# A change to a kernel

A Trainium2 kernel in raw Bass. Each change is traced through the code before it is run; then its result is given, and at the end why.

## The inputs

From the reference program:

~~~python
D_MODEL = 1024
BATCH = 1
SEQ = 1024
DEPTH = 1
MEM_LEN = 256
HEAD_DIM = 64
SWA_HEADS = 8
SWA_KV_HEADS = 2
WINDOW = 128
BLOCK = 128
N_BUCKETS = 32
MAX_DISTANCE = 128
GLA_HEADS = 4
GLA_DK = 32
GLA_DV = 64
GLA_RANK = 16
GLA_TAU = 16.0
GLA_CHUNK = 32
MEM_HEADS = 4
D_FF = 2816
EPS = 1e-6
SWA_Q_W = SWA_HEADS * HEAD_DIM
SWA_KV_W = SWA_KV_HEADS * HEAD_DIM
GLA_QK_W = GLA_HEADS * GLA_DK
GLA_V_W = GLA_HEADS * GLA_DV
MEM_Q_W = MEM_HEADS * HEAD_DIM
MIX_W = SWA_Q_W + GLA_V_W + MEM_Q_W
IN_SIZES = (SWA_Q_W, SWA_KV_W, SWA_KV_W, GLA_QK_W, GLA_QK_W, GLA_V_W, GLA_V_W, GLA_RANK, MEM_Q_W)
IN_W = SWA_Q_W + 2 * SWA_KV_W + 2 * GLA_QK_W + 2 * GLA_V_W + GLA_RANK + MEM_Q_W
kernel_name = "hymba_swa_sink_gla_memxattn_macaron"
_drawn_inputs = setup_inputs
def setup_inputs(seed: int = 0) -> dict:
    key = jax.random.key(seed)
    ks = jax.random.split(key, 24)
    L, D = DEPTH, D_MODEL
    return {
        "x": _normal(ks[0], (BATCH, SEQ, D), 1.0),
        "mem": _normal(ks[1], (BATCH, MEM_LEN, D), 1.0),
        "ffn1_norm": _gain(ks[2], (L, D)),
        "ffn1_w_gate": _normal(ks[3], (L, D, D_FF), D ** -0.5),
        "ffn1_w_up": _normal(ks[4], (L, D, D_FF), D ** -0.5),
        "ffn1_w_down": _normal(ks[5], (L, D_FF, D), D_FF ** -0.5),
        "mix_norm": _gain(ks[6], (L, D)),
        "mem_norm": _gain(ks[7], (L, D)),
        "w_in": _normal(ks[8], (L, D, IN_W), D ** -0.5),
        "w_mem_kv": _normal(ks[9], (L, D, 2 * MEM_Q_W), D ** -0.5),
        "swa_q_norm": _gain(ks[10], (L, HEAD_DIM)),
        "swa_k_norm": _gain(ks[11], (L, HEAD_DIM)),
        "swa_sinks": _normal(ks[12], (L, SWA_HEADS), 0.5),
        "rel_bias": _normal(ks[13], (N_BUCKETS, SWA_HEADS), 0.2),
        "gla_w_gate_up": _normal(ks[14], (L, GLA_RANK, GLA_QK_W), GLA_RANK ** -0.5),
        "gla_b_gate": _normal(ks[15], (L, GLA_QK_W), 0.01),
        "gla_out_norm": _gain(ks[16], (L, GLA_DV)),
        "mem_q_norm": _gain(ks[17], (L, HEAD_DIM)),
        "mem_k_norm": _gain(ks[18], (L, HEAD_DIM)),
        "w_out": _normal(ks[19], (L, MIX_W, D), MIX_W ** -0.5),
        "ffn2_norm": _gain(ks[20], (L, D)),
        "ffn2_w_gate": _normal(ks[21], (L, D, D_FF), D ** -0.5),
        "ffn2_w_up": _normal(ks[22], (L, D, D_FF), D ** -0.5),
        "ffn2_w_down": _normal(ks[23], (L, D_FF, D), D_FF ** -0.5),
    }
def setup_inputs(seed=0):
    import zlib
    import numpy as np
    out = dict(_drawn_inputs(seed))
    spreads = {}
    factors = {'mem_norm': 8.0,
     'swa_q_norm': 8.0,
     'swa_k_norm': 8.0,
     'swa_sinks': 64.0,
     'rel_bias': 13.095,
     'gla_b_gate': 43.909,
     'gla_out_norm': 11.306,
     'mem_q_norm': 8.0,
     'mem_k_norm': 8.0,
     'ffn2_norm': 3.103}
    for name, (base, spread) in spreads.items():
        noise = np.random.default_rng([zlib.crc32(name.encode()), seed]).standard_normal(out[name].shape)
        drawn = base * np.exp(spread * noise) if base else spread * noise
        out[name] = __import__('jax').numpy.asarray(drawn.astype(out[name].dtype))
    for name, factor in factors.items():
        out[name] = (out[name] * factor).astype(out[name].dtype)
    return out
~~~

## The kernel

This version passes the check below. Parts that the changes do not touch are left out, as marked.

~~~python
from contextlib import ExitStack
import itertools
import numpy as np
import concourse.bass as bass
from concourse import mybir
F32 = mybir.dt.float32
F32R = mybir.dt.float32r
U8 = mybir.dt.uint8
ALU = mybir.AluOpType
ACT = mybir.ActivationFunctionType
AX = mybir.AxisListType
P = 128
D = 1024
T = 1024
KT = D // P
HALF = 512
NHALF = T // HALF
F = 2816
PAIRS = F // (2 * P)
KK = KT // 2
KB = 1024
# ... lines 22 to 24 left out
HEAD = 64
SWA_HEADS = 8
# ... lines 27 to 30 left out
GLA_DK, GLA_DV, GLA_RANK, GLA_TAU = 32, 64, 16, 16.0
# ... lines 32 to 45 left out
def split_product(nc, out, w_hi, w_lo, x_hi, x_lo, first, last, resumed=False):
# ... lines 47 to 49 left out
def build(nc, x_in, mem_in, w_gate1, w_up1, w_down1, w_proj, w_mem, w_out, w_gate2, w_up2, w_down2, gains_in,
# ... lines 51 to 53 left out
    with ctx:
        sb = lambda name, shape, dt=F32: ctx.enter_context(nc.sbuf_tensor(name, shape, dt))
        sem = lambda name: ctx.enter_context(nc.semaphore(name))
        def phase(*tensors):
            with ExitStack() as stack:
                return [stack.enter_context(nc.sbuf_tensor(name, shape, dt)) for name, shape, dt in tensors]
        ident = sb("ident", [P, P])
        ones = sb("ones", [P, P])
        head_ones_raw = phase(("head_ones_raw", [P, P], F32))[0]
        head_ones = sb("head_ones", [P, P], F32R)
        eps = sb("eps", [P, 1])
# ... lines 65 to 75 left out
        def place(at, *tensors):
            skip = [(f"skip{next(places)}", [P, at // 4], F32)] if at else []
            return phase(*skip, *tensors)[len(skip):]
        xT, hT_hi, hT_lo = place(0, ("xT", [P, KT, T], F32), ("hT_hi", [P, KT, T], F32R), ("hT_lo", [P, KT, T], F32R))
# ... lines 80 to 84 left out
        glu, rstd = place(196 * KB, ("glu", [P, NHALF, HALF], F32), ("rstd", [P, T], F32))
# ... lines 86 to 88 left out
        x_dram = nc.dram_tensor("x_dram", (D, T), F32, kind="Internal").ap()
# ... lines 90 to 113 left out
        squares = {0: place(128 * KB, ("squares0", [P, KT, HALF], F32))[0],
# ... lines 115 to 125 left out
        p_hi, p_lo = place(120 * KB, ("p_hi", [P, 3, D], F32R), ("p_lo", [P, 3, D], F32R))
        p_raw = place(184 * KB, ("p_raw", [P, 3, D], F32))[0]
        (PT1, spans, Pg1, A_T0, A_T1, decays, edges, k_hat_tok, state, span_end, chunk_decay, row_max, shift, sink_shift,
         sink_exp, row_sum, row_inv) = place(
            120 * KB,
# ... lines 131 to 137 left out
        square_hi = place(180 * KB, ("square_hi", [P, 2, HALF], F32R))[0]
        square_lo = place(196 * KB, ("square_lo", [P, 2, HALF], F32R))[0]
        bias, Pg0 = place(184 * KB, ("bias", [P, SWA_HEADS, 2 * P], F32), ("Pg0", [P, 4, 2 * P], F32))
        P_of = [Pg0[:], Pg1[:], rstd[:].rearrange("p (h k) -> p h k", h=4)]
        PT = (glu, PT1, glu)
        ps = ctx.enter_context(nc.psum_tensor("ps", [P, 8, HALF], F32))
        BANK_X, BANK_Y, BANK_BIAS, BANK_WARM, BANK_NORM = (0, 2), (1, 3), 4, 5, 6
# ... lines 145 to 149 left out
        gains_scaled, masks_ready = sem("gains_scaled"), sem("masks_ready")
        mem_landed, bias_stored, bias_landed = sem("mem_landed"), sem("bias_stored"), sem("bias_landed")
        gains_landed, rel_bias_landed = sem("gains_landed"), sem("rel_bias_landed")
        bias_row_summed, bias_row_ready = sem("bias_row_summed"), sem("bias_row_ready")
        p_landed = [sem(f"p_landed{i}") for i in range(3)]
        p_hi_ready = sem("p_hi_ready")
        p_ready = sem("p_ready")
        (tok_summed, proj_ready, proj_taken, mem_hi_ready, mem_lo_ready, mem_split, mem_summed, mem_rooted, mem_normed, gate_ready,
         gate_biased, gate_min, gate_log, gate_summed, pool_product, diag_summed, diag_taken, head_squared, head_summed,
         head_rooted, head_normed, out_gate_tanh, out_gate_ready, out_added, gla_gated, gla_hi_ready, gla_lo_ready, state_cleared,
         head_inverted) = [sem(n) for n in (
            "tok_summed proj_ready proj_taken mem_hi_ready mem_lo_ready mem_split mem_summed mem_rooted mem_normed gate_ready "
# ... lines 162 to 164 left out
        scored, probs_ready, inverted, scaled, turned, pt_ready, values_done, shifted, sums_ready = [sem(n) for n in (
            "scored probs_ready inverted scaled turned pt_ready values_done shifted sums_ready").split()]
        (biased, swa_hi_ready, swa_lo_ready, mem_y_hi_ready, mem_y_lo_ready, spans_landed, span_summed, decay_ready, q_gated,
         k_gated, edge_ready, diag_set, level_ready, level_taken, k_hat_turned, k_hat_copied, kv_ready, state_ready,
         state_spread, o_ready, o_copied) = [sem(n) for n in (
# ... lines 170 to 172 left out
        const_landed = sem("const_landed")
        const_set = sem("const_set")
        x_landed = [sem(f"x_landed{i}") for i in range(8)]
# ... lines 176 to 182 stand in the diff
        squared = sem("squared")
        sumsq_added = sem("sumsq_added")
        norm_summed = sem("norm_summed")
        norm_rooted = sem("norm_rooted")
# ... lines 187 to 192 stand in the diff
        w_summed, op_hi, op_ready = sem("w_summed"), sem("op_hi"), sem("op_ready")
        wd_summed = {n: sem(f"wd_summed{n}") for n in ("S1", "S2", "S3", "S4")}
        prod_done, copied, added, silued, acted, act_t = [sem(n) for n in "prod_done copied added silued acted act_t".split()]
        act_stored = {r: sem(f"act_stored{r}") for r in PARTS}
        wd_landed = {q: [sem(f"wd_landed{q}_{c}") for c in range(3)] for q in ("11", "12", "21", "22")}
# ... lines 198 to 205 stand in the diff
        def lower(t, l):
            s = P >> (l + 1)
            return t.rearrange("p (a u c) -> p a u c", u=2, c=s)[:, :, 0, :]
# ... lines 209 to 214 left out
        class Base:
            def __init__(self, f):
                self.pair = f * PAIRS
                self.part = f * len(HEAD_PARTS) * KK
# ... lines 219 to 245 left out
        def part_count(f, r, j):
            return Base(f).part + HEAD_PARTS.index(r) * KK + j + 1
        def scaled_x(f, m, h):
            r = (("T1", "T4"), ("T3", "B22"))[h][m // KK]
            return part_raw(f, r, m % KK)
# ... lines 251 to 257 left out
        def prep_scale(dve, f, m):
            x_in_place(dve, f, 0, m)
            nc.vector.tensor_scalar(scaled_x(f, m, 0), part(xT, m, 0), gains[:, 2 * f, m:m + 1], None, ALU.mult
                                    ).then_inc(x_scaled, 1)
# ... lines 262 to 270 stand in the diff
            else:
                x_in_place(dve, f, h, m)
                ins = nc.vector.scalar_tensor_tensor(out=at, in0=part(xT, m, h), scalar=gains[:, 2 * f, m:m + 1], in1=by,
# ... lines 274 to 295 left out
        def part_source(f, r, j):
            return part_raw(f, {"B11": "T1", "B21": "T4", "B12": "T3", "T1": "T2", "T2": "B22"}.get(r, r), j)
        def split_hi(act, f, r, j):
            if r[0] == "B":
                act.wait_ge(x_normed, x_normed_count(f, int(r[2]) - 1, j + KK * (int(r[1]) - 1)))
            else:
                act.wait_ge(part_added[r], f * KK + j + 1)
            if r in (("T3", "T4"), ("T2", "T3"))[f]:
                act.wait_ge(prod_done, Base(f).head_prod + HEAD_PARTS.index("B12") * 4 + 4)
            nc.scalar.activation(part_hi_of(f, r, j), part_source(f, r, j), ACT.Copy).then_inc(part_hi, 1)
        def split_lo(dve, f, r, j):
            dve.wait_ge(part_hi, part_count(f, r, j))
            if r == "T2":
                dve.wait_ge(part_ready, part_count(f, "T1", j))
# ... lines 310 to 316 stand in the diff
            return ring8[:] if u == RING else ring[:, (u + RING - 1) % RING, :, :]
        def head_op_hi(act, f, u):
            q, x = UNITS[u]
            act.wait_ge(w_landed[x][q], 16 * (Base(f).pair + 1))
            if u == RING and f == 1:
                act.wait_ge(norm_summed, 3 * NHALF)
            nc.scalar.activation(unit_slot(u)[:, 0, :], w_of(x, q), ACT.Copy).then_inc(op_hi, 1)
# ... lines 324 to 330 left out
        def head_tensor(pe, f):
            b = Base(f)
            for part_i, r in enumerate(HEAD_PARTS[:4]):
                h = int(r[2]) - 1
                units = list(range(4 * (int(r[1]) - 1), 4 * int(r[1])))
                if f == 0 and r == "B11":
                    pe.wait_ge(op_ready, b.head_op + 2)
                    for k in range(KK):
                        pe.wait_ge(part_ready, part_count(f, r, k))
                        kc = slice(k * P, (k + 1) * P)
                        for u in units[:2]:
                            mm = split_product(nc, ps[:, pair_bank(h, 0, u), :], unit_slot(u)[:, 0, kc],
                                               unit_slot(u)[:, 1, kc], part_hi_of(f, r, k), part_lo_of(f, r, k),
# ... lines 344 to 349 stand in the diff
                    pe.wait_ge(op_ready, b.head_op + u + 1)
                    first = u % 4 == 0
                    if f == 1 and u == 2:
                        pe.wait_ge(out_added, 2 * KT)
                    for k in range(KK):
                        if first:
                            pe.wait_ge(part_ready, part_count(f, r, k))
                        kc = slice(k * P, (k + 1) * P)
                        mm = split_product(nc, ps[:, pair_bank(h, int(q[0]) - 1, x), :], unit_slot(u)[:, 0, kc],
# ... lines 359 to 364 stand in the diff
            b = Base(f)
            act.wait_ge(prod_done, b.head_prod + 8 * h + 5 + 2 * a)
# ... lines 367 to 373 stand in the diff
            dve.wait_ge(silued, 4 * b.pair + 2 * h + a + 1)
            dve.wait_ge(prod_done, b.head_prod + 8 * h + 6 + 2 * a)
            wait(dve, act_t, 4 * b.pair)
            for name in ("B11", "B21", "B22"):
                wait(dve, act_stored[name], 16 * b.pair)
            nc.vector.tensor_tensor(out_[:], ps[:, pair_bank(h, a, 1), :], at[:], ALU.mult).then_inc(acted, 1)
        def w_source(f, x, q, i, later):
            rows = slice(0, PAIRS * P) if q[0] == "1" else slice(PAIRS * P, F)
            half = slice(0, HALF) if q[1] == "1" else slice(HALF, D)
            return ffn_weights[f][x][rows, half][bass.ds(i * P + later * P, P), :]
        def w_of(x, q):
            return w_raw[:, x, ("11", "12", "21", "22").index(q), :]
        def load_w(sp, f, x, q, i, later=0):
# ... lines 387 to 401 left out
        def split_op_hi(act, f, i, e):
# ... lines 403 to 410 left out
            nc.scalar.activation(ring[:, e % RING, 0, :], op_source(e), ACT.Copy).then_inc(op_hi, 1)
# ... lines 412 to 416 left out
        def ahead(i, s, last):
# ... lines 418 to 420 left out
            return None if last else (i + 1, e - OPS)
# ... lines 422 to 491 left out
        def head_scalar(act, f):
            def hi(r):
                for j in range(KK):
                    split_hi(act, f, r, j)
            def ops(*es):
                for e in es:
                    split_op_hi(act, f, 1, e)
# ... lines 499 to 507 left out
        def ffn_scalar(act, f):
            b = Base(f)
            def copy_x(i, x, done, dst, free):
# ... lines 511 to 515 left out
                nc.scalar.activation(dst[:], ps[:, BANK_X[x], :], ACT.Copy).then_inc(copied, 1)
# ... lines 517 to 562 left out
        def head_vector(dve, f):
# ... lines 564 to 569 left out
            def ops(*es):
                for e in es:
                    split_op_lo(dve, f, 1, e)
# ... lines 573 to 664 left out
        def store_act(sp, f, r, i):
# ... lines 666 to 669 left out
            else:
                order = ("B11", "B21", "B12", "B22") if isinstance(i, int) and i == 0 else ("B11", "B22", "B21")
                wait(sp, acted, 4 * n + order.index(r) + 1)
# ... lines 673 to 724 left out
        def down_op_hi(act, f, k):
# ... lines 726 to 733 left out
            nc.scalar.activation(down_ring[:, down_slot(k), 0, :], down_source(f, k), ACT.Copy).then_inc(op_hi, 1)
# ... lines 735 to 866 left out
        def down_sync(sp, f):
# ... lines 868 to 877 left out
            for r in ("B22", "B21"):
# ... lines 879 to 886 left out
            for r in ("B11", "B22", "B21", "T1", "T2", "T3", "T4"):
# ... lines 888 to 900 left out
        def spans_pool(pool):
# ... lines 902 to 908 left out
            for l in range(SPLITS):
                c = P >> (l + 1)
                mid = lower(at, l)[:, :, c - 1:c].to_broadcast([P, HEAD // c, c])
# ... lines 912 to 915 left out
        def norm_steps(n):
            if n == 2:
                return [(m, h) for h in range(NHALF) for m in range(KT)]
# ... lines 919 to 922 left out
        def split_count(n, m, h):
            return norm_steps(n).index((m, h)) + 1
        def norm_sum(pe, n, halves=range(NHALF)):
            for h in halves:
# ... lines 927 to 932 stand in the diff
            c = square_count(2, KT - 1, h)
            pe.wait_ge(squared, c)
            nc.tensor.matmul(ps[:, BANK_NORM + h, :], ones[:, :], glu[:, c % 2, :], start=False, stop=True
                             ).then_inc(norm_summed, 1)
        def norm_root(act, n, halves=range(NHALF)):
            for h in halves:
                bank = ps[:, BANK_NORM + h, :]
                act.wait_ge(norm_summed, NHALF * n + h + 1)
                nc.scalar.activation(bank, bank, ACT.Sqrt, bias=eps[:, 0:1], scale=1.0 / D).then_inc(norm_rooted, 1)
        def norm_recip(dve, n, halves=range(NHALF)):
            for h in halves:
                dve.wait_ge(norm_rooted, NHALF * n + h + 1)
                nc.vector.reciprocal(rstd[:, h * HALF:(h + 1) * HALF],
                                     ps[:, BANK_NORM + h, :]).then_inc(rstd_ready, 1)
                dve.wait_ge(rstd_ready, NHALF * n + h + 1)
        def part(tensor, m, h):
            return tensor[:, m, h * HALF:(h + 1) * HALF]
        def norm_hi(act, n, m, h):
# ... lines 951 to 953 left out
            nc.scalar.activation(part(hT_hi, m, h), part(xT, m, h), ACT.Copy,
                                 scale=gains[:, n, m:m + 1]).then_inc(h_hi_ready, 1)
        def square_steps(n):
            if n == 1:
                return norm_steps(1)
            return [(m, h) for m in range(5) for h in range(NHALF)] + [(m, h) for h in range(NHALF) for m in range(5, KT)]
        def add_count(n, m, h):
            added_on_pool = [(i, j) for i, j in square_steps(n) if n == 1 or i < KT - 1]
            return 2 * KT * (n - 1) + added_on_pool.index((m, h)) + 1
        def square_count(n, m, h):
            return 2 * KT * (n - 1) + square_steps(n).index((m, h)) + 1
        def sumsq_count(n):
            return 2 * KT * n
        def norm_square(act, n, m, h):
# ... lines 968 to 970 left out
            earlier = square_steps(n).index((m, h)) - 2
            if earlier < 0:
                wait(act, sumsq_added, c - 2)
            elif n == 2 and square_steps(n)[earlier] == (KT - 1, 0):
                act.wait_ge(norm_summed, 2 * NHALF + 1)
# ... lines 976 to 979 left out
            nc.scalar.activation(glu[:, c % 2, :], part(xT, m, h), ACT.Square).then_inc(squared, 1)
# ... lines 981 to 1016 left out
        def unit_scalar(act, u):
# ... lines 1018 to 1029 left out
            nc.scalar.activation(p_hi[:, s, :], p_raw[:, s, :], ACT.Copy).then_inc(p_hi_ready, 1)
# ... lines 1031 to 1059 left out
        for i, (n, _) in enumerate(groups):
# ... lines 1061 to 1064 left out
        normed = [("mk0", 0), ("mk1", 0)] + [(n, h) for n in ("k", "q0", "q1", "q2", "q3", "mq0", "mq1")
                                             for h in range(NHALF)]
        def normed_at(i):
            n, h = normed[i]
            cols = slice(h * HALF, (h + 1) * HALF)
            if n[:2] == "mk":
                return mkT[:, int(n[2]), :], head_gains[:, 3:4]
            if n[:2] == "mq":
                return mqT[:, int(n[2]), cols], head_gains[:, 2:3]
            if n[0] == "q":
                return qT[:, int(n[1]), cols], head_gains[:, 0:1]
            return kT[:, cols], head_gains[:, 1:2]
        def width(i):
            return MEM if normed[i][0][:2] == "mk" else HALF
        GLA_OUT = len(normed)
# ... lines 1080 to 1083 left out
        def head_square(act, i, src, w):
            wait(act, head_summed, i - 1)
            if i < GLA_OUT:
                nc.scalar.activation(square_hi[:, i % 2, 0:w], src, ACT.Square).then_inc(head_squared, 1)
            nc.scalar.activation(head_buffer(i, w), src, ACT.Square).then_inc(head_squared, 1)
# ... lines 1089 to 1106 left out
        def head_root(act, i, w):
            act.wait_ge(head_summed, i + 1)
            nc.scalar.activation(head_bank(i, w), head_bank(i, w), ACT.Sqrt, bias=eps[:, 0:1],
                                 scale=1.0 / HEAD).then_inc(head_rooted, 1)
        def head_norm(dve, i, at, gain, w):
            dve.wait_ge(head_rooted, i + 1)
            bank = head_bank(i, w)
            nc.vector.reciprocal(bank, bank).then_inc(head_inverted, 1)
# ... lines 1115 to 1129 left out
        def proj_tensor(pe):
            for i, (n, h) in enumerate(groups):
# ... lines 1132 to 1136 left out
                wait(pe, proj_taken, i - 3)
                if i == NG - 2:
                    pe.wait_ge(diag_taken, 1)
                if i == NG - 1:
                    spans_of(pe, 0)
                    pe.wait_ge(proj_taken, NG - 2)
                    pe.wait_ge(head_normed, len(normed))
# ... lines 1144 to 1188 left out
                if small and small[0] == "gate":
                    g = small[1]
                    pe.wait_ge(proj_taken, gi[("glr", g)] + 1)
# ... lines 1192 to 1195 left out
                    mm.then_inc(gate_ready, 1)
                elif small:
# ... lines 1198 to 1200 left out
                    head_sum(pe, j, width(j))
# ... lines 1202 to 1208 left out
        def mem_split_scalar(act):
            act.wait_ge(mem_landed, 16)
            for k in range(KT):
                nc.scalar.activation(memT_hi[:, k, :], memT[:, k, :], ACT.Copy,
                                     scale=mem_gain[:, k:k + 1]).then_inc(mem_hi_ready, 1)
# ... lines 1214 to 1219 left out
        def proj_scalar(act):
            mem_split_scalar(act)
            act.wait_ge(tok_summed, 1)
            nc.scalar.activation(ps[:, 5, 0:KT], ps[:, 5, 0:KT], ACT.Sqrt, bias=eps[:, 0:1],
                                 scale=1.0 / D).then_inc(mem_rooted, 1)
            norm_root(act, 1)
            act.wait_ge(mem_lo_ready, KT)
            nc.scalar.activation(memT[:], memT[:], ACT.Square).then_inc(mem_split, 3)
            nc.scalar.activation(head_ones[:], head_ones_raw[:], ACT.Copy).then_inc(head_squared, 1)
            for i, (n, h) in enumerate(groups):
                for u in prefetch.get(i, []):
                    unit_scalar(act, u)
                if i == NB - 1:
                    act.wait_ge(mem_summed, 1)
                    nc.scalar.activation(ps[:, 5, KT:KT + 2], ps[:, 5, KT:KT + 2], ACT.Sqrt, bias=eps[:, 0:1],
# ... lines 1235 to 1246 stand in the diff
                    bank = ps[:, 4 + g, :]
                    act.wait_ge(gate_min, g + 1)
                    nc.scalar.activation(bank, bank, ACT.Abs).then_inc(gate_log, 1)
                    act.wait_ge(gate_log, 3 * g + 1)
                    nc.scalar.activation(bank, bank, ACT.Exp, scale=-1.0).then_inc(gate_log, 1)
                    act.wait_ge(gate_log, 3 * g + 2)
# ... lines 1253 to 1258 stand in the diff
            nc.vector.reciprocal(rstd_tok[:, 0:KT], ps[:, 5, 0:KT]).then_inc(mem_normed, 1)
            dve.wait_ge(mem_normed, 1)
            for i, (n, h) in enumerate(groups):
                if i == 3:
                    norm_recip(dve, 1)
                if i == NB:
                    dve.wait_ge(mem_rooted, 3)
                    nc.vector.reciprocal(rstd_tok[:, KT:KT + 2], ps[:, 5, KT:KT + 2]).then_inc(mem_normed, 1)
                    nc.vector.reciprocal(memT[:, 0, :], ps[:, 4, 0:MEM]).then_inc(mem_normed, 1)
# ... lines 1268 to 1281 left out
                elif n == "mv":
                    ins = nc.vector.tensor_scalar(mv[:, h, :], bank[:, 0:2 * P], rstd_tok[:, KT + h:KT + h + 1], None,
                                                  ALU.mult)
                elif n in ("mk0", "mk1"):
                    ins = nc.vector.tensor_tensor(mkT[:, int(n[2]), :], bank[:, 0:MEM], memT[:, 0, :], ALU.mult)
                elif n == "gq":
                    ins = nc.vector.scalar_tensor_tensor(out=gqk[:, 0, cols], in0=bank, scalar=float(GLA_DK) ** -0.5,
                                                         in1=rstd[:, cols], op0=ALU.mult, op1=ALU.mult)
                elif n == "glr":
                    ins = nc.vector.tensor_tensor(glu[0:GLA_RANK, h, :], bank[0:GLA_RANK, :],
                                                  rstd[0:GLA_RANK, cols], ALU.mult)
                else:
# ... lines 1294 to 1297 left out
                    ins = nc.vector.tensor_tensor(dst, bank, rstd[:, cols], ALU.mult)
                ins.then_inc(proj_taken, 1)
                small = delayed(i)
                if small and small[0] == "gate":
# ... lines 1302 to 1304 left out
                    dve.wait_ge(gate_ready, g + 1)
                    nc.vector.tensor_tensor(of, of, gate_bias[:].unsqueeze(1).to_broadcast([P, 4, P]), ALU.add
# ... lines 1307 to 1387 left out
        def denominators(dve, u, n):
# ... lines 1389 to 1393 left out
            nc.vector.reciprocal(row_inv[:, hs], row_sum[:, hs]).then_inc(inverted, 1)
        def mix_tensor(pe):
# ... lines 1396 to 1430 left out
            def turn_k_hat(n):
                pe.wait_ge(edge_ready, n + 1)
                pe.wait_ge(level_taken, SPLITS * (n + 1))
                nc.tensor.transpose(ps[:, VALUE_BANK, 0:P], edges[:, n % 2, 1, :], ident[:, :]).then_inc(k_hat_turned, 1)
# ... lines 1435 to 1475 left out
            for n in range(NB):
                more = n + 1 < NB
                mem_scores(n)
                if n == 0:
                    pe.wait_ge(proj_taken, NG)
# ... lines 1481 to 1505 left out
        def mix_scalar(act):
            def gate_decays(n):
# ... lines 1508 to 1514 left out
                nc.scalar.activation(decays[:, 0:SPLITS + 1, :],
                                     ps[:, SPAN_BANK:SPAN_BANK + 2, :].rearrange("p b (l t) -> p (b l) t", t=P), ACT.Exp,
                                     scale=1.0 / GLA_TAU).then_inc(decay_ready, 1)
                act.wait_ge(decay_ready, 4 * n + 1)
                nc.scalar.activation(chunk_decay[:, n:n + 1], total, ACT.Exp).then_inc(decay_ready, 1)
                nc.scalar.activation(decays[:, SPLITS + 1, :], ps[:, SPAN_BANK + 1, 3 * P:4 * P], ACT.Exp, bias=total,
                                     scale=-1.0 / GLA_TAU).then_inc(decay_ready, 1)
# ... lines 1522 to 1550 left out
            def k_hat_copy(n):
                act.wait_ge(k_hat_turned, n + 1)
                wait(act, kv_ready, n)
                nc.scalar.activation(k_hat_tok[:], ps[:, VALUE_BANK, 0:P], ACT.Copy).then_inc(k_hat_copied, 1)
# ... lines 1555 to 1558 left out
            def out_gate(n):
                wait(act, out_gate_ready, n)
                nc.scalar.activation(tanh_of[:], ggT[:, :, blk(n)], ACT.Tanh, scale=0.5).then_inc(out_gate_tanh, 1)
# ... lines 1562 to 1569 left out
            def mem_hi(n):
                act.wait_ge(values_done, unit_count(2, n))
                nc.scalar.activation(hT_hi[:, 6:8, blk(n)], ps[:, O_BANK, 2 * P:4 * P].rearrange("p (j t) -> p j t", j=2),
                                     ACT.Copy).then_inc(mem_y_hi_ready, 1)
# ... lines 1574 to 1598 left out
        def mix_vector(dve):
# ... lines 1600 to 1604 left out
            def mem_denominators(n):
                dve.wait_ge(probs_ready, probs_count(2, n))
                wait(dve, scaled, scaled_count(2, n - 1))
                nc.vector.reciprocal(row_inv[:, 8:12], row_sum[:, 8:12]).then_inc(inverted, 1)
# ... lines 1609 to 1677 left out
        def mix_pool(pool):
# ... lines 1679 to 1689 left out
            def scale(u, n):
# ... lines 1691 to 1702 left out
            pool.wait_ge(head_summed, len(normed))
# ... lines 1704 to 1723 left out
        def gla_hi(act, c):
            j, cols, at = gla_item(c)
            act.wait_ge(gla_gated, c + 1)
            nc.scalar.activation(hT_hi[:, 4 + j, cols], at, ACT.Copy).then_inc(gla_hi_ready, 1)
# ... lines 1728 to 1777 left out
        def out_scalar(act):
            square = lambda c: head_square(act, GLA_OUT + c, gla_item(c)[2], HALF)
# ... lines 1780 to 1791 left out
            for i, (m, h) in enumerate(square_steps(2)):
# ... lines 1793 to 1795 left out
                if i == OUT_NORM - 1:
# ... lines 1797 to 1799 left out
                    norm_root(act, 2, [0])
                if i == OUT_NORM:
                    for j in range(KK):
                        split_hi(act, 1, "B11", j)
# ... lines 1804 to 1806 left out
        def out_vector(dve):
# ... lines 1808 to 1817 left out
            for i, g in enumerate(OUT_ORDER):
                m, h = g // 2, g % 2
                if i == OUT_NORM:
                    for u in range(2):
                        head_op_lo(dve, 1, u)
                    norm_recip(dve, 2, [0])
                if i == OUT_NORM + 1:
                    for j in range(KK):
                        prep_norm(dve, 1, 0, j)
                        if j:
                            split_lo(dve, 1, "B11", j - 1)
                    split_lo(dve, 1, "B11", KK - 1)
# ... lines 1830 to 1833 left out
                nc.vector.tensor_tensor(part(xT, m, h), ps[:, out_bank(g), :], part(xT, m, h), ALU.add
# ... lines 1835 to 1838 left out
        def x_sync(sp, h):
            for c in range(4):
                sp.dma_start(xT[:, 2 * c:2 * c + 2, h * HALF:(h + 1) * HALF],
                             x_in.rearrange("(m p) t -> p m t", p=P)[:, 2 * c:2 * c + 2, h * HALF:(h + 1) * HALF]
                             ).then_inc(x_landed[4 * h + c], 16)
        def spill_x(sp, i):
# ... lines 1845 to 1856 stand in the diff
            x_sync(sp, 0)
            for x in range(2):
                load_w(sp, 0, x, "11", 0)
            x_sync(sp, 1)
            for q in ("21", "12", "22"):
                for x in range(2):
                    load_w(sp, 0, x, q, 0)
            for dst, src in consts:
                sp.dma_start(dst, src).then_inc(const_landed, 16)
# ... lines 1866 to 1873 left out
            sp.dma_start(bias[:], skewed.rearrange("h (p u) -> p h u", u=ROW - 1)[:, :, 0:2 * P]).then_inc(bias_landed, 16)
            sp.wait_ge(proj_ready, last_group[PROJ.index("mq1")])
# ... lines 1876 to 1899 left out
        def _(pool):
            nc.gpsimd.memset(eps[:], EPS).then_inc(const_set, 1)
            nc.gpsimd.memset(ones[:], 1.0).then_inc(const_set, 1)
            nc.gpsimd.memset(rel_bias[:], MASKED).then_inc(const_set, 1)
            pool.wait_ge(bias_row_ready, 1)
            pool.dma_start(bias_dram.rearrange("(h p u) -> h p u", h=SWA_HEADS, p=P),
                           bias_row[:].unsqueeze(1).to_broadcast([SWA_HEADS, P, ROW])).then_inc(bias_stored, 16)
# ... lines 1907 to 1909 left out
            pool.wait_ge(proj_taken, gi[("gq", 1)] + 1)
            nc.gpsimd.tensor_tensor(ggT[:, 0, :], gqk[:, 0, :], gqk[:, 1, :], ALU.mult).then_inc(pool_product, 1)
            for i in range(GLA_OUT):
                head_square_lo(pool, i, width(i))
# ... lines 1914 to 1918 left out
        def _(act):
            act.dma_start(gains[:], gains_in).then_inc(gains_landed, 16)
            act.wait_ge(const_set, 3)
            act.dma_start(rel_bias[0:N_BUCKETS, :], rel_bias_in).then_inc(rel_bias_landed, 16)
            act.dma_start(bucket_of[:], bucket_of_in).then_inc(rel_bias_landed, 16)
            nc.scalar.activation(rstd_tok[:, 0:1], eps[:], ACT.Sqrt)
            def square(m, h):
                act.wait_ge(x_landed[4 * h + m // 2], 16)
                nc.scalar.activation(squares[h][:, m, :], part(xT, m, h), ACT.Square).then_inc(x_squared, 1)
            def hi(f, r):
                for j in range(KK):
                    split_hi(act, f, r, j)
            def ops(f, *us):
                for u in us:
# ... lines 1933 to 1948 stand in the diff
                norm_hi(act, 1, m, h)
                norm_square(act, 1, m, h)
# ... lines 1951 to 1953 left out
            ops(1, 4, 5)
            hi(1, "B21")
            ops(1, 6, 7)
            norm_root(act, 2, [1])
            ffn_scalar(act, 1)
        @block.vector
        def _(dve):
            dve.wait_ge(gains_landed, 16)
            def prep(f):
                def ops(*us):
                    for u in us:
                        head_op_lo(dve, f, u)
# ... lines 1966 to 1974 stand in the diff
                            split_lo(dve, f, "B11", j - 1)
                    split_lo(dve, f, "B11", KK - 1)
                    ops(2, 3)
                    dve.wait_ge(bias_row_summed, 1)
                    nc.vector.tensor_copy(bias_row[:], ps[0:SWA_HEADS, BANK_BIAS, 0:ROW]).then_inc(bias_row_ready, 1)
                for j in range(KK):
# ... lines 1981 to 1990 stand in the diff
            for c, by in ((0, float(HEAD) ** -0.5), (2, float(HEAD) ** -0.5), (4, 0.5)):
                nc.vector.tensor_scalar(head_gains[:, c:c + 1], head_gains[:, c:c + 1], by, None,
                                        ALU.mult).then_inc(gains_scaled, 1)
            nc.vector.tensor_reduce(head_of[:], ident[:].rearrange("p (h d) -> p h d", d=GLA_DK), AX.X, ALU.add
# ... lines 1995 to 2003 left out
        @block.tensor
        def _(pe):
# ... lines 2006 to 2022 stand in the diff
            mix_tensor(pe)
            out_tensor(pe)
            ffn_tensor(pe, 1)
def _columns(w):
    return np.ascontiguousarray(w.reshape(KT, P, -1, P).transpose(2, 1, 0, 3)).reshape(-1, D)
# ... lines 2028 to 2046 left out
def kernel(**inputs):
# ... lines 2048 to 2051 left out
    at = {"q": 0, "k": 512, "v": 640, "gq": 768, "gk": 896, "gv": 1024, "gg": 1280, "glr": 1536, "mq": 1552}
# ... lines 2053 to 2061 left out
    swa_rows = w_out[:SWA_HEADS * HEAD].reshape(2, 4, HEAD, D).transpose(1, 0, 2, 3).reshape(-1, D)
# ... lines 2063 to 2095 left out
~~~

## The check

Each version is built for the chip and then run in the instruction-level simulator with its race detector on. The run must end, and the outputs must be finite and agree with the reference within bounds. A version can fail by a data race, a semaphore race, a deadlock, NaN or inf, wrong values, a read of memory that it has not written, or a refusal by the build. The simulator fills memory that was never written with NaN and refuses most reads of bytes that still belong to an earlier tile.

## Change 1, to the kernel above

~~~diff
--- before.py
+++ after.py
@@ -176,7 +176,7 @@
         consts = [(mem_gain[:], mem_gain_in), (head_gains[:], head_gains_in),
                   (sinks[:], sinks_in.rearrange("(a n) -> a n", a=1).to_broadcast([P, SWA_HEADS])),
                   (gate_bias[:], gate_bias_in.rearrange("n a -> a n").to_broadcast([P, P])), (gate_up_w[:], gate_up_in),
-                  (ident[:], ident_in), (head_ones_raw[:], head_ones_in)]
+                  (head_ones_raw[:], head_ones_in)]
         NCONST = len(consts)
         h_hi_ready = sem("h_hi_ready")
         h_ready = sem("h_ready")
@@ -187,6 +187,7 @@
         rstd_ready = sem("rstd_ready")
         masks_landed, span_built, spans_stored = sem("masks_landed"), sem("span_built"), sem("spans_stored")
         x_squared, x_scaled, x_normed = [sem(n) for n in "x_squared x_scaled x_normed".split()]
+        rstd_step = sem("rstd_step")
         part_added = {n: sem(f"part_added{n}") for n in ("T1", "T2", "T3", "T4")}
         part_hi, part_ready = sem("part_hi"), sem("part_ready")
         w_landed = [{q: sem(f"w_landed{x}_{q}") for q in ("11", "12", "21", "22")} for x in range(2)]
@@ -198,8 +199,7 @@
         b_landed = [sem(f"b_landed{i}") for i in range(DOWN_RING // 2)]
         xr_landed = [sem(f"xr_landed{i}") for i in range(4)]
         step_done, tile_done, down_added = sem("step_done"), sem("tile_done"), sem("down_added")
-        x_spilled = sem("x_spilled")
-        y_stored = sem("y_stored")
+        x_stored = sem("x_stored")
         def upper(t, l):
             s = P >> (l + 1)
             return t.rearrange("p (a u c) -> p a u c", u=2, c=s)[:, :, 1, :]
@@ -262,9 +262,13 @@
         def x_normed_count(f, h, m):
             return f * 2 * KT + h * KT + m + 1
         def prep_norm(dve, f, h, m):
-            if m == 0:
+            at, by = scaled_x(f, m, h), rstd[:, h * HALF:(h + 1) * HALF]
+            if f == 0 and h == 0 and m < KK:
+                by = ps[:, BANK_NORM + h, :]
+                if m == 0:
+                    dve.wait_ge(rstd_step, rstd_spread(h))
+            elif m == (KK if f == 0 and h == 0 else 0):
                 dve.wait_ge(rstd_ready, NHALF * 2 * f + h + 1)
-            at, by = scaled_x(f, m, h), rstd[:, h * HALF:(h + 1) * HALF]
             if f == 0 and h == 0 and m < KK:
                 dve.wait_ge(x_scaled, m + 1)
                 ins = nc.vector.tensor_tensor(at, at, by, ALU.mult)
@@ -310,7 +314,7 @@
             if r == "B22":
                 dve.wait_ge(x_normed, x_normed_count(f, 1, KT - 1))
                 if f == 1:
-                    dve.wait_ge(x_spilled, 16 * 2 * KT)
+                    dve.wait_ge(x_stored, 16 * 2 * KT)
             nc.vector.tensor_tensor(part_lo_of(f, r, j), part_source(f, r, j), part_hi_of(f, r, j).bitcast(F32), ALU.subtract
                                     ).then_inc(part_ready, 1)
         def unit_slot(u):
@@ -344,6 +348,10 @@
                                                k == 0, False, True)
                             if k == KK - 1:
                                 mm.then_inc(prod_done, 1)
+                    pe.wait_ge(x_squared, 2 * KT)
+                    for m in range(3, KT):
+                        mm = tok_sum(1, m, False, m == KT - 1)
+                    mm.then_inc(norm_summed, 1)
                     units = units[2:]
                 for u in units:
                     q, x = UNITS[u]
@@ -359,6 +367,8 @@
                                            unit_slot(u)[:, 1, kc], part_hi_of(f, r, k), part_lo_of(f, r, k),
                                            r[1] == "1" and k == 0, r[1] == "2" and k == KK - 1, True)
                     mm.then_inc(prod_done, 1)
+                    if f == 0 and r == "B11" and u == 2:
+                        rstd_rows(pe, 1)
                     if f == 1 and r == "B11" and first:
                         norm_sum_out(pe, 1)
         def head_silu(act, f, h, a, at):
@@ -367,7 +377,7 @@
             act.wait_ge(x_normed, x_normed_count(f, 1, KT - 1))
             wait(act, acted, 4 * b.pair)
             if f == 1:
-                act.wait_ge(x_spilled, 16 * 2 * KT)
+                act.wait_ge(x_stored, 16 * 2 * KT)
             nc.scalar.activation(at[:], ps[:, pair_bank(h, a, 0), :], ACT.Silu).then_inc(silued, 1)
         def head_gated(dve, f, h, a, at, out_):
             b = Base(f)
@@ -927,6 +937,37 @@
                 pe.wait_ge(sumsq_added, sumsq_count(n))
                 nc.tensor.matmul(ps[:, BANK_NORM + h, :], ones[:, :], rstd[:, h * HALF:(h + 1) * HALF],
                                  start=True, stop=True).then_inc(norm_summed, 1)
+        QUARTER = P // 4
+        tok_rstd = place(196 * KB, ("tok_rstd", [P, NHALF, P], F32))[0]
+        def tok_inverted(h):
+            return 2 * h + 1
+        def rstd_spread(h):
+            return 2 * h + 2
+        def tok_bank(h):
+            return ps[:, (BANK_WARM, BANK_NORM + 1)[h], 0:P]
+        def tok_sum(h, m, first, last):
+            for t in range(4):
+                mm = nc.tensor.matmul(tok_bank(h)[t * QUARTER:(t + 1) * QUARTER, :], ones[:, 0:QUARTER],
+                                      squares[h][:, m, t * P:(t + 1) * P], start=first, stop=last)
+            return mm
+        def rstd_rows(pe, h):
+            pe.wait_ge(rstd_step, tok_inverted(h))
+            for t in range(4):
+                mm = nc.tensor.matmul(ps[:, BANK_NORM + h, t * P:(t + 1) * P],
+                                      ident[:, t * QUARTER:t * QUARTER + 1].to_broadcast([P, P]), tok_rstd[:, h, :],
+                                      start=True, stop=True)
+            mm.then_inc(rstd_step, 1)
+        def tok_root(act, h):
+            act.wait_ge(norm_summed, h + 1)
+            nc.scalar.activation(tok_bank(h), tok_bank(h), ACT.Sqrt, bias=eps[:, 0:1], scale=1.0 / D
+                                 ).then_inc(norm_rooted, 1)
+        def tok_recip(dve, h):
+            dve.wait_ge(norm_rooted, h + 1)
+            nc.vector.reciprocal(tok_rstd[:, h, :], tok_bank(h)).then_inc(rstd_step, 1)
+        def rstd_copy(act, h):
+            act.wait_ge(rstd_step, rstd_spread(h))
+            nc.scalar.activation(rstd[:, h * HALF:(h + 1) * HALF], ps[:, BANK_NORM + h, :], ACT.Copy
+                                 ).then_inc(rstd_ready, 1)
         def norm_sum_out(pe, h):
             pe.wait_ge(sumsq_added, add_count(2, KT - 2, h))
             nc.tensor.matmul(ps[:, BANK_NORM + h, :], ones[:, :], rstd[:, h * HALF:(h + 1) * HALF], start=True, stop=False)
@@ -1235,12 +1276,6 @@
                                          scale=1.0 / D).then_inc(mem_rooted, 1)
                     nc.scalar.activation(ps[:, 4, 0:MEM], ps[:, 4, 0:MEM], ACT.Sqrt, bias=eps[:, 0:1],
                                          scale=1.0 / D).then_inc(mem_rooted, 1)
-                if (n, h) in normed:
-                    j = normed.index((n, h))
-                    act.wait_ge(proj_taken, i + 1)
-                    if j == 0:
-                        act.wait_ge(gate_ready, 2)
-                    head_square(act, j, normed_at(j)[0], width(j))
                 small = delayed(i)
                 if small and small[0] == "gate":
                     g = small[1]
@@ -1253,6 +1288,12 @@
                     nc.scalar.activation(bank, bank, ACT.Ln, bias=ones[:, 0:1]).then_inc(gate_log, 1)
                 elif small:
                     head_root(act, small[1], width(small[1]))
+                if (n, h) in normed:
+                    j = normed.index((n, h))
+                    act.wait_ge(proj_taken, i + 1)
+                    if j == 0:
+                        act.wait_ge(gate_ready, 2)
+                    head_square(act, j, normed_at(j)[0], width(j))
         def proj_vector(dve):
             mem_split_vector(dve)
             dve.wait_ge(mem_rooted, 1)
@@ -1845,12 +1886,12 @@
             g = OUT_ORDER[i]
             m, h = g // 2, g % 2
             sp.wait_ge(out_added, i + 1)
-            sp.dma_start(x_dram[m * P:(m + 1) * P, h * HALF:(h + 1) * HALF], part(xT, m, h)).then_inc(x_spilled, 16)
+            sp.dma_start(x_dram[m * P:(m + 1) * P, h * HALF:(h + 1) * HALF], part(xT, m, h)).then_inc(x_stored, 16)
         def y_sync(sp):
             for m, h in norm_steps(1):
                 sp.wait_ge(down_added, x_final(1, m, h))
-                sp.dma_start(out[m * P:(m + 1) * P, h * HALF:(h + 1) * HALF], part(xT, m, h)).then_inc(y_stored, 16)
-            sp.wait_ge(y_stored, 16 * 2 * KT)
+                sp.dma_start(out[m * P:(m + 1) * P, h * HALF:(h + 1) * HALF], part(xT, m, h)).then_inc(x_stored, 16)
+            sp.wait_ge(x_stored, 16 * 4 * KT)
         block = ctx.enter_context(nc.Block())
         @block.sync
         def _(sp):
@@ -1933,16 +1974,23 @@
                     head_op_hi(act, f, u)
             for m in range(KT):
                 square(m, 0)
-            ops(0, 0, 1)
-            norm_root(act, 0, [0])
-            for m in range(KT):
+            ops(0, 0)
+            tok_root(act, 0)
+            ops(0, 1)
+            for m in range(KK):
                 square(m, 1)
+            for j in range(KK):
+                split_hi(act, 0, "B11", j)
+                square(KK + j, 1)
+            rstd_copy(act, 0)
             ops(0, 2, 3)
-            hi(0, "B11")
+            tok_root(act, 1)
             ops(0, 4, 5)
-            hi(0, "B21")
+            split_hi(act, 0, "B21", 0)
+            rstd_copy(act, 1)
+            for j in range(1, KK):
+                split_hi(act, 0, "B21", j)
             ops(0, 6, 7)
-            norm_root(act, 0, [1])
             ffn_scalar(act, 0)
             act.wait_ge(const_landed, 16 * NCONST)
             for m, h in norm_steps(1)[12:]:
@@ -1966,9 +2014,9 @@
                 if f == 0:
                     for m in range(KK):
                         prep_scale(dve, f, m)
-                    ops(0, 1)
-                    norm_recip(dve, 0, [0])
-                if f == 0:
+                    ops(0)
+                    tok_recip(dve, 0)
+                    ops(1)
                     for j in range(KK):
                         prep_norm(dve, f, 0, j)
                         if j:
@@ -1981,10 +2029,13 @@
                     prep_norm(dve, f, 0, KK + j)
                     if j:
                         split_lo(dve, f, "B21", j - 1)
+                    elif f == 0:
+                        tok_recip(dve, 1)
                 ops(4)
                 split_lo(dve, f, "B21", KK - 1)
                 ops(5, 6, 7)
-                norm_recip(dve, 2 * f, [1])
+                if f == 1:
+                    norm_recip(dve, 2, [1])
             prep(0)
             ffn_vector(dve, 0)
             dve.wait_ge(const_landed, 16 * NCONST)
@@ -2006,17 +2057,26 @@
             pe.wait_ge(const_set, 3)
             for _ in range(WARM):
                 nc.tensor.matmul(ps[:, BANK_WARM, 0:P], ones[:, :], ones[:, :], start=True, stop=True)
-            def sum_squares(h):
-                for m in range(KT):
-                    pe.wait_ge(x_squared, KT * h + m + 1)
-                    mm = nc.tensor.matmul(ps[:, BANK_NORM + h, :], ones[:, :], squares[h][:, m, :], start=m == 0,
-                                          stop=m == KT - 1)
-                mm.then_inc(norm_summed, 1)
-            sum_squares(0)
-            pe.wait_ge(rel_bias_landed, 32)
+            def keep_warm(times):
+                for _ in range(times):
+                    nc.tensor.matmul(ps[:, 0, 0:P], ones[:, :], ones[:, :], start=True, stop=True)
+            for m in range(KT):
+                pe.wait_ge(x_squared, m + 1)
+                mm = tok_sum(0, m, m == 0, m == KT - 1)
+                if m % 2 and m < KT - 1:
+                    keep_warm(1)
+            mm.then_inc(norm_summed, 1)
+            pe.wait_ge(rel_bias_landed, 48)
             nc.tensor.matmul(ps[0:SWA_HEADS, BANK_BIAS, 0:ROW], rel_bias[:, :], bucket_of[:, :], start=True, stop=True
                              ).then_inc(bias_row_summed, 1)
-            sum_squares(1)
+            pe.wait_ge(x_squared, KT + 1)
+            tok_sum(1, 0, True, False)
+            keep_warm(2)
+            rstd_rows(pe, 0)
+            for m in (1, 2):
+                pe.wait_ge(x_squared, KT + m + 1)
+                tok_sum(1, m, False, False)
+            keep_warm(2)
             ffn_tensor(pe, 0)
             pe.wait_ge(const_landed, 16 * NCONST)
             proj_tensor(pe)
~~~

### Trace

1. The hunks in order.
 - `consts` loses `(ident[:], ident_in)`, so `NCONST` falls from 7 to 6.
 - Semaphore `rstd_step` is new. `x_spilled` and `y_stored` become one `x_stored`, so the semaphore count is unchanged.
 - `prep_norm` reads bank 6 instead of `rstd` for f=0, h=0, m<4, and waits on `rstd_step`.
 - `split_lo` and `head_silu` wait on `x_stored` at 256.
 - `head_tensor` gains the sums of half 1 for m=3..7, and `rstd_rows(pe, 1)`.
 - New helpers: `tok_rstd` at 196 KB, `tok_bank` (bank 5 or 7), `tok_sum`, `rstd_rows`, `tok_root`, `tok_recip`, `rstd_copy`.
 - In `proj_scalar`, `head_square` moves after the delayed step.
 - `spill_x` and `y_sync` use `x_stored`, with a last wait at 512.
 - The scalar, vector and tensor blocks are reordered. The tensor block's wait on `rel_bias_landed` goes from 32 to 48.

2. Who writes `ident` now? The removed tuple fed `for dst, src in consts: sp.dma_start(dst, src)`. No hunk adds a line with `ident_in`. The new reader is `ident[:, t * QUARTER:t * QUARTER + 1].to_broadcast([P, P])` in `rstd_rows`, early in the tensor block. The later printed readers, `turn_k_hat` and the `tensor_reduce` of `ident`, still stand. The raised count 48 suggests a third DMA meant to land on `rel_bias_landed`. Does any exist?

3. The increments of `rel_bias_landed` are printed in the scalar block: `act.dma_start(rel_bias[0:N_BUCKETS, :], rel_bias_in).then_inc(rel_bias_landed, 16)` and `act.dma_start(bucket_of[:], bucket_of_in).then_inc(rel_bias_landed, 16)`. Together they give 32. The scalar block's lines from its `def _(act)` down to `def ops(f, *us)` are printed without a gap, and the hunk that follows begins at line 1933, inside `ops`. No third increment is in them. Of `rel_bias_landed`, the last hunk changes only the wait.

4. Could an unchanged, left-out line carry a third increment? The old wait was `pe.wait_ge(rel_bias_landed, 32)`, guarding `rel_bias` and `bucket_of`, which are exactly two DMAs of 16. A third increment in the old kernel would have let 32 be met by a different pair of transfers. The Trainium skill's DMA page says that only the full increment means that all data has landed, and that sharing one semaphore between transfers in flight lets a wait pass early; the old, passing kernel would then have had that race. A hidden third source is therefore most unlikely, and no added line in the diff supplies one.

5. The tensor queue by hand.
 - `const_set` reaches 3 from the three printed memsets, and the WARM matmuls write bank 5.
 - For m=0, `x_squared` is at least 1 and `tok_sum(0, 0, True, False)` issues four matmuls into partitions 0-31, 32-63, 64-95 and 96-127 of bank 5, columns 0-127.
 - m=1, 3 and 5 each add one `keep_warm` matmul into bank 0. For m=7 `stop` is True and `norm_summed` becomes 1.
 - Next comes `pe.wait_ge(rel_bias_landed, 48)`. The semaphore stands at 32 and nothing remaining raises it.

 The queue stops here.

6. Are the squares feeding step 5 reachable? Scalar waits on `x_landed[0..3]`, and those loads are issued first by `x_sync(sp, 0)`. `squares0` lies at 128-144 KB. Scalar's `square(m, 0)` for m=0..7 brings `x_squared` to 8, so the tensor engine does reach the wait.

7. Is anything illegal or racing before that point? `tok_sum` starts its outputs at partitions 0, 32, 64 and 96, which the Trainium skill's tensor page allows as column tiles. Each quadrant's first matmul has start=True, and the zero region is a bank by the quadrants written, so the four groups do not clear each other. `tok_root(act, 0)` reads and writes bank 5 only after `norm_summed` reaches 1, and no later printed tensor instruction before the stop writes bank 5. `tok_recip(dve, 0)` follows `norm_rooted` and takes `rstd_step` to 1. `tok_rstd` takes 2·128·4 = 1024 bytes at 196 KB, under `glu`; where `squares[1]` lies is left out.

8. What do the others do then? Vector reaches `prep_norm(dve, 0, 0, 0)` and waits for `rstd_step` >= 2. That second increment is in `rstd_rows(pe, 0)`, behind the stopped wait. Scalar goes through the squares and the `B11` splits; `split_hi` for j=0 waits on `x_normed`, which vector cannot raise. The GpSimd queue waits on `bias_row_ready`, which needs `bias_row_summed` from the matmul just behind the stopped wait. All four therefore stall, and no remaining increment of `rel_bias_landed` frees them.

9. The remaining places, briefly. If the wait could pass, `rstd_copy(act, 0)` and the first `prep_norm` multiplications would both read bank 6 once `rstd_step` is 2, with nothing visible ordering them. The Trainium skill's PSUM page counts read against read on one bank and quadrant as a collision. `rstd_rows` would also read `ident` with no printed writer. Both lie behind the wait and are not met.

10. `x_stored`: the 16 spill DMAs give 256 and the 16 output DMAs give 512. The outputs come after `down_added` of the second FFN, which depends on the waits at 256, so that merge closes. The `proj_scalar` reorder runs long after the stop. `rstd_spread(0)` = 2 and `tok_inverted(1)` = 3 are consistent with one chain of increments.

11. Weighing. The certain fault on every schedule is `pe.wait_ge(rel_bias_landed, 48)` against 32 available. The bank 6 reads and the unwritten `ident` come later and cannot be reached. The forecast is that the run stops with the tensor engine waiting for ever. The only doubt is an unseen third increment.

Verdict before the run: it deadlocks (chance of passing: 3 in 100).

### Result

The version deadlocked.

~~~text
DeadlockException: Deadlock detected!
simulate(): machine quiescent with 52 timeline(s) still parked — deadlock:
  core 0 I-1210: parked on SemWait { wait: SyncWait { sync_type: semaphore, id: 108, ant_name: Some("bias_row_ready"), wait_mode: sem_ge_imm, wait_value: Some(1), wait_reg: None }, receive_overhead_ns: 8 }
  core 0 I-1922: parked on SemWait { wait: SyncWait { sync_type: semaphore, id: 195, ant_name: Some("x_normed"), wait_mode: sem_ge_imm, wait_value: Some(1), wait_reg: None }, receive_overhead_ns: 8 }
  core 0 I-4473: parked on SemWait { wait: SyncWait { sync_type: semaphore, id: 196, ant_name: Some("rstd_step"), wait_mode: sem_ge_imm, wait_value: Some(2), wait_reg: None }, receive_overhead_ns: 11 }
[cut]
~~~

## Trying a fix

Step 5 found it, and step 8 explains the waits on `bias_row_ready` (1), `x_normed` (1) and `rstd_step` (2): 48 is awaited, 32 arrive. Lowering it would expose step 9's unwritten `ident`; the missing 16 must come from a transfer of `ident_in`. The message is cut.

~~~diff
--- before.py
+++ after.py
@@ -1963,4 +1963,5 @@
             act.dma_start(rel_bias[0:N_BUCKETS, :], rel_bias_in).then_inc(rel_bias_landed, 16)
             act.dma_start(bucket_of[:], bucket_of_in).then_inc(rel_bias_landed, 16)
+            act.dma_start(ident[:], ident_in).then_inc(rel_bias_landed, 16)
             nc.scalar.activation(rstd_tok[:, 0:1], eps[:], ACT.Sqrt)
             def square(m, h):
~~~

Three transfers of 16 meet the wait for 48 exactly, and `rstd_rows` then reads a landed `ident`. Later readers follow the tensor engine's wait through `rstd_step`. The `rstd_step` increments alternate with their waits up to 4. The remaining risk is what the deadlock hid: both vector and scalar reading bank 6, and `tok_rstd` placed under `glu` beside buffers whose places are left out. A pass is likely. Chance of passing: 88 in 100.

The patched version passed the check.

The run confirms that a third transfer of 16 meets the wait for 48 and that the rest of the change passes the check; the patched version was not run on a chip. The patch cures the fault and gives up nothing. The forecast's bank 6 risk, "both vector and scalar reading bank 6", is none: `rstd_copy(act, 0)` comes after the `B11` split for j=3, which waits for all four products.

## Why change 1 failed

A wait for at least a count ends only if the increments that can reach it before it ends add up to at least that count. The rule comes from the code: each DMA adds its stated 16, and no other printed line raises this semaphore.

Before the change, the wait of 32 matched its two loads, and `ident` came through `consts`, guarded by `const_landed`.

A chip would hang too, since the increment is missing from the program itself; this was not run.

The trace in hindsight. The forecast was right, by the real cause: steps 3 and 5 decided it.

Step 9 is false in "nothing visible ordering them". `rstd_copy(act, 0)` follows four `B11` `split_hi` calls, and the one for j=3 waits for `x_normed` at 4, so all four products that read bank 6 come first.

Step 8 is false in "goes through the squares and the `B11` splits": scalar stops at the first split, with 8 + 4 = 12 squares issued.

Step 4 is too strict in "would have let 32 be met by a different pair of transfers": a third increment ordered after the wait, or after the two that it counts, could not have done so. The deadlock settles only that no third increment reaches the wait. Step 9's other fault, `ident` without a writer, is real by the printed code but was masked by the stop; the patched version loads it.

To carry over. When a load is taken out of one semaphore's list and another semaphore's wait is raised, find the new DMA line and add up all the increments of that other semaphore against the wait. Before calling two reads of a bank unordered, follow the waits of the earlier calls on the same queue.
